# A change to a kernel

A Trainium2 kernel in Tile. Each change is traced through the code before it is run; then its result is given, and at the end why.

## The inputs

From the reference program:

~~~python
D_MODEL = 2048
BATCH = 1
SEQ = 256
DEPTH = 2
MIX_WIDTH = D_MODEL
GLA_HEADS = 8
GLA_DV = (MIX_WIDTH // 2) // GLA_HEADS
GLA_DK = GLA_DV // 2
GLA_GATE_RANK = 16
GLA_GATE_TAU = 16.0
GLA_CHUNK = 64
SB_HEADS = 8
SB_DH = (MIX_WIDTH // 2) // SB_HEADS
SB_BLOCK = 128
D_FF = 4 * D_MODEL
EPS = 1e-6
COL_SIZES = (
    GLA_HEADS * GLA_DK,
    GLA_HEADS * GLA_DK,
    GLA_HEADS * GLA_DV,
    GLA_HEADS * GLA_DV,
    GLA_GATE_RANK,
    SB_HEADS * SB_DH,
    SB_HEADS * SB_DH,
    SB_HEADS * SB_DH,
)
D_IN = sum(COL_SIZES)
COL_SPLITS = tuple(int(v) for v in np.cumsum(COL_SIZES)[:-1])
kernel_name = "hybrid_gla_stickbreaking_parallel_heads"
_drawn_inputs = setup_inputs
def setup_inputs(seed: int = 0) -> dict:
    key = jax.random.key(seed)
    ks = jax.random.split(key, 16)
    f32 = jnp.float32
    nrm = lambda k, shape, s: jax.random.normal(k, shape, f32) * s
    gain = lambda k, shape: 1.0 + 0.02 * jax.random.normal(k, shape, f32)
    return {
        "x": jax.random.normal(ks[0], (BATCH, SEQ, D_MODEL), f32),
        "attn_norm": gain(ks[1], (DEPTH, D_MODEL)),
        "w_in": nrm(ks[2], (DEPTH, D_MODEL, D_IN), D_MODEL ** -0.5),
        "w_gate_up": nrm(ks[3], (DEPTH, GLA_GATE_RANK, GLA_HEADS * GLA_DK), GLA_GATE_RANK ** -0.5),
        "b_gate": nrm(ks[4], (DEPTH, GLA_HEADS * GLA_DK), 0.1),
        "gla_out_norm": gain(ks[5], (DEPTH, GLA_DV)),
        "sb_q_norm": gain(ks[6], (DEPTH, SB_DH)),
        "sb_k_norm": gain(ks[7], (DEPTH, SB_DH)),
        "sb_out_norm": gain(ks[8], (DEPTH, SB_DH)),
        "w_o": nrm(ks[9], (DEPTH, MIX_WIDTH, D_MODEL), MIX_WIDTH ** -0.5),
        "mlp_norm": gain(ks[10], (DEPTH, D_MODEL)),
        "w_up": nrm(ks[11], (DEPTH, D_MODEL, D_FF), D_MODEL ** -0.5),
        "w_down": nrm(ks[12], (DEPTH, D_FF, D_MODEL), D_FF ** -0.5),
    }
def setup_inputs(seed=0):
    import zlib
    import numpy as np
    out = dict(_drawn_inputs(seed))
    spreads = {}
    factors = {'b_gate': 2.973,
     'gla_out_norm': 6.064,
     'sb_q_norm': 7.746,
     'sb_k_norm': 8.0,
     'sb_out_norm': 3.82}
    for name, (base, spread) in spreads.items():
        noise = np.random.default_rng([zlib.crc32(name.encode()), seed]).standard_normal(out[name].shape)
        drawn = base * np.exp(spread * noise) if base else spread * noise
        out[name] = __import__('jax').numpy.asarray(drawn.astype(out[name].dtype))
    for name, factor in factors.items():
        out[name] = (out[name] * factor).astype(out[name].dtype)
    return out
~~~

## The kernel

This version passes the check below. Parts that the changes do not touch are left out, as marked.

~~~python
import heapq
import math
from contextlib import ExitStack, nullcontext
import concourse.bass as bass
import concourse.tile as tile
from concourse import mybir
from concourse._compat import with_exitstack
from concourse.masks import make_identity
F32 = mybir.dt.float32
F32R = mybir.dt.float32r
BF16 = mybir.dt.bfloat16
AF = mybir.ActivationFunctionType
ALU = mybir.AluOpType
# ... lines 14 to 25 stand in the diff
D = 2048
T = 256
NT = T // P
KT = D // P
# ... lines 30 to 34 left out
RANK = 16
GATE_TAU = 16.0
NEG = -1e30
C_GQ, C_GK, C_GV, C_GG = 0, 512, 1024, 2048
C_LR = 3072
C_SQ, C_SK, C_SV = 3088, 4112, 5136
# ... lines 41 to 44 left out
    class Hold:
        def __init__(self, kind):
            self.kind = kind
            self.m = None
            self.left = 0
# ... lines 50 to 74 left out
    def take(self, kind, piece):
        hold = Plan.Hold(kind)
        piece.takes.append(hold)
        return hold
    def release(self, hold, *pieces):
        for p in Plan.flat(pieces):
            p.frees.append(hold)
            hold.left += 1
# ... lines 83 to 103 left out
        line = {
            e: [p for p in self.pieces if p.engine == e and not p.apart]
            for e in ("PE", "SP", "POOL")
        }
        free = dict.fromkeys(("PE", "SP", "POOL", "DVE", "ACT", "NONE"), 0.0)
        left = {p: len(p.deps) for p in self.pieces}
        at = dict.fromkeys(self.pieces, 0.0)
        ready = {"DVE": [], "ACT": [], "NONE": [], "APART": []}
# ... lines 112 to 201 left out
):
# ... lines 203 to 205 left out
    def nm(s):
        uid[0] += 1
        return f"{s}_{uid[0]}"
    cpool = ctx.enter_context(tc.tile_pool(name="const", bufs=1, side="right"))
    xpool = ctx.enter_context(tc.tile_pool(name="resid", bufs=1, side="right"))
    apool = ctx.enter_context(tc.tile_pool(name="acts", bufs=ACTS))
    ppool = ctx.enter_context(tc.tile_pool(name="parts", bufs=4))
    wpool = ctx.enter_context(tc.tile_pool(name="weights", bufs=3, side="right"))
    tpool = ctx.enter_context(tc.tile_pool(name="temps", bufs=2, side="right"))
    spool = ctx.enter_context(tc.tile_pool(name="stats", bufs=6, side="right"))
    pools = {}
    scopes = {}
    def open_scope(space, **want):
# ... lines 219 to 221 left out
        for key, bufs in want.items():
            pools[key] = es.enter_context(
                tc.tile_pool(
                    name=nm(key), bufs=bufs, reuse_waits="tile",
# ... lines 226 to 229 left out
    def act_tile(dt, shape=(P, 4, T)):
        return apool.tile(list(shape), dt, tag="act", name=nm("act"))
# ... lines 232 to 240 left out
    def tmp(tag, shape, dt=F32, bufs=2):
        pool = pools["att"] if tag in ATT else pools["mlp"] if tag in MLP else tpool
        return pool.tile(list(shape), dt, tag=tag, name=nm(tag), bufs=bufs)
    open_scope("psum", m=1)
    turn_of = [0]
    def t2_tile(hold=None, shape=(P, 512)):
        if hold is None:
            m = turn_of[0] = (turn_of[0] + 1) % T2
        else:
            m = hold.m
        return tpool.tile(list(shape), F32, tag=f"t2_{m}", name=nm("t"), bufs=1)
    def stat(n):
# ... lines 253 to 258 stand in the diff
    kc = {}
    def new_kdz():
        kdz["t"] = tmp("kdz", [P, 3, 512], bufs=1)
        nc.gpsimd.memset(kdz["t"], 0.0)
    def build_constants(holds):
        for key, shape, dt in (
# ... lines 265 to 299 left out
        kc["lrT"] = tmp("lrT", [RANK + 1, T], bufs=1)
        nc.gpsimd.memset(kc["lrT"], 1.0)
    NA = KT * DEPTH
    NB = NA + 4 * DEPTH
# ... lines 304 to 314 stand in the diff
            r += DEPTH * n
    def turn_gains(b):
        n = (NA, NB)[b]
        pg = ps_tile()
        nc.tensor.transpose(pg[:, :n], graw[b], ident[:n, :n])
        return nc.vector.tensor_copy(gcol[b], pg[:, :n]).ins
    def gain(key, l, k=0):
        b, r0, n = cols[key]
# ... lines 323 to 328 left out
    gqk = cpool.tile([P, DEPTH], F32, name="gqk")
# ... lines 330 to 344 left out
    def load_x(n, parts=1):
# ... lines 346 to 350 left out
    held = []
    newest = {}
    def after(n, fn):
        held.append((clock[0] + n, fn))
    def tick():
# ... lines 356 to 358 left out
            held.remove(h)
        with ExitStack() as es:
            for ins in newest.values():
# ... lines 362 to 384 stand in the diff
            return self.t[i]
        def parts(self, k):
            t = self.t[k // 2]
            return t[:, k % 2, 0, :], t[:, k % 2, 1, :]
        def both(self, k):
            return self.t[k // 2][:, k % 2].rearrange("p a t -> p (a t)")
# ... lines 391 to 397 stand in the diff
            a11, a21, a12, a22 = (t[:, k, r * P : (r + 1) * P] for k in range(2) for r in range(2))
            n = 4 if keep else 3
            e.append(t2_tile(hold)[:, : n * P].rearrange("p (k c) -> p k c", c=P))
            s = e[0][:, 3, :] if keep else a21
            nc.vector.tensor_tensor(e[0][:, 2, :], a21, a11, ALU.subtract)
            nc.vector.tensor_tensor(s, a21, a22, ALU.subtract)
            nc.vector.tensor_tensor(e[0][:, 0, :], a11, s, ALU.subtract)
# ... lines 405 to 415 stand in the diff
                nc.scalar.activation(d[:, :, 0, :], src, AF.Copy)
        def low():
            for d, src in todo:
                nc.vector.tensor_tensor(d[:, :, 1, :], src, f32(d[:, :, 0, :]), ALU.subtract)
        return sums, high, low
    def operand_parts(op, n, h2, key, l, place):
        i = 2 * n + h2
        got = []
# ... lines 424 to 451 left out
    turned0 = {}
    def norm_operand(op, n, key, l, between=None):
        both = [operand_parts(op, n, h2, key, l, ps_tile) for h2 in range(2)]
        got = None
        if between:
            for part in both:
                part[0]()
            got = between()
        for h2, (turn, high, low, scaled) in enumerate(both):
            i = 2 * n + h2
            if not between:
                turn()
            high()
            low()
            if fast(i):
                k = FAST.index(i)
                if k % 2 == 0:
                    turned0["t"] = act_tile(F32, (P, 2, 2, T))
                turned0[i] = turned0["t"][:, k % 2]
                after(1, lambda scaled=scaled, i=i: scaled(turned0[i]))
        return got
    def norm_squares(n, ssq, hold=None):
        junk = t2_tile(hold)
        for tt in range(NT):
# ... lines 476 to 478 left out
    def new_ssq():
        return spool.tile([P, NT, 4], F32, tag="ssq", name=nm("ssq"), bufs=2)
# ... lines 481 to 484 left out
    def weight_parts(w2d, r0, c0, kt, width, fine=False, halves=1, order=lambda k: None):
        full = 2048 // kt
        raw = wpool.tile([P, kt, full], F32, tag="raw", name=nm("raw"))
        src = w2d[r0 : r0 + kt * P, c0 : c0 + width].rearrange("(k p) n -> p k n", p=P)
        step = 1 if fine else kt // halves
        for s in range(0, kt, step):
            nc.sync.dma_start(raw[:, s : s + step, :width], src[:, s : s + step, :])
        for s in range(2):
            hk = kt // 2
            hi = ppool.tile([P, hk, full], F32R, tag="whi", name=nm("whi"), bufs=4)
            lo = ppool.tile([P, hk, full], F32R, tag="wlo", name=nm("wlo"), bufs=4)
            step = 1 if fine else hk
            for q in range(0, hk, step):
# ... lines 498 to 509 stand in the diff
                    ).ins
            yield hi, lo
    def first_unit(op, w2d, c0, width, hooks, order):
        acc = [new_bank(m) for m in (5, 7)]
        ahead = None
        for i in range(4):
            def prep(i):
                return list(weight_parts(
                    w2d, 4 * i * P, c0, 4, width, fine=i < 1, halves=2,
                    order=lambda k: order(i, k),
                ))
            parts = ahead or prep(i)
            for s, (whi, wlo) in enumerate(parts):
                for j in range(2):
                    k = 4 * i + 2 * s + j
                    xh, xl = op.parts(k)
                    for tt in range(NT):
# ... lines 527 to 532 left out
                        ).ins
# ... lines 534 to 538 left out
        return acc
    st = {}
# ... lines 541 to 552 stand in the diff
        load_x(n)
        with tc.issue_after(st["mm"]):
            norm_operand(hT, n, "attn", 0)
# ... lines 556 to 558 left out
        after((3, 5, 6, 7)[n], lambda n=n: norm_squares(n, ssq_first))
# ... lines 560 to 563 left out
    gv0 = act_tile(F32, (P, NT, 512))
# ... lines 565 to 569 left out
    DEEP = {"w": 3, "r": RAWS - 3, "p": 4, "q": RING - 4, "l": LOWS, "d": ADDS}
    plan = Plan()
    add, aside, take, release = plan.add, plan.aside, plan.take, plan.release
    free = {m: [] for m in range(1, 9)}
    banks = {}
    done, x_done, natural, last = {}, {}, {}, {}
    slots = {k: [] for k in DEEP}
    count = {"load": 0, "high": 0}
    opened = {"att": [], "mlp": []}
    using = {"att": [], "mlp": []}
    def kept():
        return Plan.Hold("act")
    def slot(kind):
        got = slots[kind]
        before = got[-DEEP[kind]] if len(got) >= DEEP[kind] else []
        got.append([])
        return before, got[-1]
    def lazy(make):
        box = []
        def get():
            if not box:
                box.append(make())
            return box[0]
        return get
    def full_tile():
        return lazy(lambda: act_tile(F32, (P, NT, 512)))
# ... lines 596 to 601 left out
        hold = take("t2", p)
        release(hold, p)
        return p
    def norm_end(ss, *deps):
        box = {}
        def total():
# ... lines 608 to 616 left out
        def __init__(self, l, kind, q=0, n2=0):
# ... lines 618 to 626 left out
        return u.kind in BIG and j in ADDED
    def by_columns(u, j):
        return added(u, j) and j == unit_order(u)[0][-1]
    def step_banks(u, j, is_fast):
        if added(u, j) and not by_columns(u, j):
            return ((2, 4, 3, 8),) * 2
        return ((2, 3), (5, 7), (1, 6), (4,)) if is_fast else ((2, 4), (3, 8))
    def weights(u, i):
        if u.kind == "o":
            src = w_o[u.l][2 * i * P : (2 * i + 2) * P, u.n2 * 1024 : (u.n2 + 1) * 1024]
        elif u.kind == "up":
# ... lines 638 to 644 stand in the diff
            src = w_down[u.l][r0 : r0 + 2 * P, u.n2 * 1024 : (u.n2 + 1) * 1024]
        return src.rearrange("(k p) n -> p k n", p=P)
    def raw_tile(kind):
        if kind == "r":
            return tmp("raw2", [P, 2, 1024], bufs=2)
        return wpool.tile([P, 2, 1024], F32, tag="raw", name=nm("raw"))
    def load(u, i):
        box = []
        kind = "r" if count["load"] % RAWS >= 3 else "w"
        count["load"] += 1
        def fn():
            box.append(raw_tile(kind))
            dst, src = box[0], weights(u, i)
# ... lines 658 to 665 left out
        before, readers = slot(kind)
        piece = add("SP", 2.9, fn, opened["mlp"] if kind == "r" else [], lag=LAND)
        piece.after = before
        return (lambda: box[0]), piece, readers
    def parts(src, readers, deps, n=2, by_dma=False, view=None, cols=None):
        box = {}
        kind = "p"
# ... lines 673 to 680 left out
        before, users = slot(kind)
# ... lines 682 to 712 left out
    def steps(u, op, j, is_fast, r, ld, readers):
        def blk(k, tt):
# ... lines 715 to 720 stand in the diff
        if not is_fast:
            by_dma = added(u, j)
            if by_dma and not by_columns(u, j):
                for k in range(2):
                    yield parts(lambda k=k: row(k), readers, ld, by_dma=True), [
                        (m, [(blk(k, tt), c)])
                        for c, ms in enumerate(((2, 4), (3, 8)))
                        for tt, m in enumerate(ms)
# ... lines 729 to 739 left out
        def first():
# ... lines 741 to 743 left out
        box = {}
        t13 = add("DVE", V2, first, ld, sums13[-1] if sums13 else [], opened["mlp"])
        t2 = vector(w(0, 1), lambda: box["13"][:, 0, :], w(1, 1), t13)
# ... lines 747 to 772 left out
    def made(op, i, get, tag, first, *source):
        box, holds = [], []
        is_fast = fast(i) if op.key != "mixed" else i < 2
        def part(k):
            if not box:
                box.extend(forms(op, i, get(), tag, holds[0] if holds else None))
            box[k]()
        e = add("DVE", 1.25, lambda: part(0), first) if is_fast else first
        b = add(
# ... lines 782 to 789 stand in the diff
        if is_fast:
            holds.append(take("t2", e))
        for hold in (*holds, *source):
            release(hold, low)
        return e, low
    def turned(n, h2, m, op, key, l, tag):
        turn, high, low, scaled = operand_parts(op, n, h2, key, l, lambda: new_bank(m))
        i = 2 * n + h2
# ... lines 798 to 807 left out
        free[m] = [b, c]
# ... lines 809 to 815 left out
        box = {}
# ... lines 817 to 850 left out
    def up_tail(u):
        box = {}
        into = u.kind not in ROWS
        norm = R[u.l]["up"] if into else R[u.l + 1]["in"]
        holds = {}
# ... lines 856 to 889 left out
        def turn(h):
            op = up.setdefault((u.l, u.q), Operand("up"))
            for i, m in enumerate(((5, 7), (1, 6))[h]):
# ... lines 893 to 909 left out
                sq = add("ACT", A1, square, a, box.get("sq"))
# ... lines 911 to 918 left out
    def big_unit(u, was, tail, after_tail):
        order, quick = unit_order(u)
# ... lines 921 to 928 left out
        raw = {j: load(u, j) for j in (range(8) if u.kind in BIG else dict.fromkeys(order))}
        for k, j in enumerate(order):
# ... lines 931 to 933 left out
            ready = done.get((u.kind if u.kind not in ROWS else "in", u.q, j))
            for m, blocks in prods:
                begin, end = m not in begun, last_use[m] == k
                begun.add(m)
                p[m] = add(
                    "PE", 3 * MM * len(blocks),
                    lambda a=(m, blocks, box, begin, end): product(*a),
                    h, lo, ready, free[m] if begin else [],
                )
                for tile_users in users:
# ... lines 944 to 951 stand in the diff
                n = 2 * was.n2 + k
                for h2 in range(2):
                    done["up", 0, 2 * n + h2] = turned(
                        n, h2, ((5, 7), (1, 6))[k][h2], hm, "mlp", u.l, "sxh"
                    )
            if 0 <= u.l < DEPTH - 1 and k < 2 and (u.at("down", 3, 1) or u.kind == "iv"):
# ... lines 958 to 964 stand in the diff
            for c, ms in enumerate(((2, 4), (3, 8))):
# ... lines 966 to 979 stand in the diff
            lds.append((box, piece, readers))
        hk = per // 2
        op = hN
        def view(t):
            return t.rearrange("p a (b n) -> p (a b) n", b=hk // 2)[:, :, :w]
        def mul(tt, m, box, i, k):
            if k == 0:
                banks[m] = new_bank(m)
# ... lines 988 to 995 left out
        for g, (raw, ld, readers) in enumerate(lds):
# ... lines 997 to 1014 left out
    def core(engine, length, fn, *deps, lag=0.0):
        p = add(engine, length, fn, *deps, opened["att"], lag=lag)
        using["att"].append(p)
        return p
    def between(length, fn, *deps):
        p = aside(length, fn, *deps, opened["att"])
        using["att"].append(p)
        return p
    def into_bank(length, fn, *deps):
        box = {}
        def run():
            box["ps"] = new_bank(box["hold"].m)
            fn(box["ps"])
        p = between(length, run, *deps)
        box["hold"] = take("bank", p)
        return p, (lambda: box["ps"]), box["hold"]
    def into(m):
        def place(length, fn, *deps):
            box = {}
            def run():
                box["ps"] = new_bank(m)
                fn(box["ps"])
            return aside(length, run, *deps, free[m]), (lambda: box["ps"]), m
        return place
    def done_with(place, *pieces):
        if isinstance(place, int):
# ... lines 1041 to 1050 stand in the diff
        return (lambda: box["rr"]), core("DVE", 0.72, lambda: box["parts"][2](), b)
    def mul_heads(dst, src, rr, nh):
        nc.vector.tensor_tensor(
            dst.rearrange("p (h d) -> p h d", d=P),
            src.rearrange("p (h d) -> p h d", d=P),
            rr.unsqueeze(2).to_broadcast([P, nh, P]),
            ALU.mult,
# ... lines 1058 to 1064 stand in the diff
            sq = lazy(lambda hold=hold: t2_tile(hold))
            def square(row=row, sq=sq):
                nc.scalar.activation(sq()[:, :w], row(), AF.Square)
            def total(i=i, sq=sq):
                nc.vector.tensor_reduce(
                    ss()[:, i * nh : (i + 1) * nh],
                    sq()[:, :w].rearrange("p (h d) -> p h d", d=P), AX.X, ALU.add,
# ... lines 1072 to 1081 stand in the diff
                ready,
# ... lines 1083 to 1088 stand in the diff
                for tt in range(NT):
                    nc.tensor.transpose(
                        pt[:, j * T + tt * P : j * T + (tt + 1) * P],
                        nat()[:, tt, (h + j) * P : (h + j + 1) * P], ident,
                    )
        a, pt, hold = into_bank(4 * TR, turn, *deps)
        def copy():
            nc.scalar.activation(
                dst()[:, h0 : h0 + 2, :], pt().rearrange("p (h t) -> p h t", t=T), AF.Copy,
                scale=1.0 if scale is None else scale(),
# ... lines 1099 to 1102 left out
    was_used = {}
    def scores(qT, kT, h, *deps):
# ... lines 1105 to 1119 left out
                        skip_group_check=True,
                    )
        def begin():
# ... lines 1123 to 1129 stand in the diff
        def zb():
            return z["b"][:, :T]
        def absolute():
            a = z["ha"] = tmp("ha", [P, W], bufs=1)
# ... lines 1134 to 1171 left out
        was_used.update(ha=[c], hh=[d])
        for hold in z["holds"]:
            release(hold, e)
        return first, e, (lambda: z["hA"])
    def sb_out(A, v, h, *deps):
        def outs(po):
            for j in range(2):
# ... lines 1179 to 1189 left out
                nc.tensor.matmul(
                    o1, A()[:, 2 * T + j * P : 2 * T + (j + 1) * P], v()[:, 1, sl],
                    start=False, stop=True, skip_group_check=True,
# ... lines 1193 to 1198 stand in the diff
        release(hold, a)
        return a, heads_norm([(o, a)], 512)
    def to_operand(op, i, o, gcol, turn_in, *deps, sums=False):
# ... lines 1202 to 1206 left out
        box = {}
        a, pt, hold = turn_in(4 * TR, turn, *deps)
# ... lines 1209 to 1227 left out
        op.holds["t", i] = take("act", b)
        c = done["o", 0, i] = add("DVE", 0.75, low, b)
        done_with(hold, b, c)
        using["att"].extend((b, c))
        return a
    def attend(l):
# ... lines 1234 to 1244 stand in the diff
            load_gate_up(l)
            if l == 0:
                load_small(small_hold)
        o = add("NONE", 0.0, begin, using["mlp"])
        small_hold = take("t2", o) if l == 0 else None
        using["att"] = []
        opened["att"] = [o]
        landed = add("NONE", 0.0, None, add("NONE", 0.0, None, o, lag=6.0))
        consts = core("DVE", 0.9, lambda: build_constants(spare), lag=9.0)
        spare = [take("t2", consts) for _ in range(2)]
        for hold in spare:
            release(hold, consts)
        for m in (2, 4, 3, 8):
            hold = Plan.Hold("bank")
# ... lines 1259 to 1267 stand in the diff
            ), landed)
            release(small_hold, a)
            def gains():
                nc.vector.tensor_copy(gcol[1], pg()[:, :NB])
                rq, rk = cols["sq"][1], cols["sk"][1]
                nc.vector.scalar_tensor_tensor(
                    gqk, gcol[1][:, rq : rq + DEPTH], 1.0 / math.sqrt(DV),
                    gcol[1][:, rk : rk + DEPTH], ALU.mult, ALU.mult,
# ... lines 1276 to 1278 left out
        def scaled(dst, m, c, w, tt):
            nc.scalar.activation(
                dst()[:, tt, c[0] : c[0] + w], banks[m][:, c[1] : c[1] + w], AF.Copy,
                scale=rst(tt),
            )
        def copies(dst, ms, p, c, w, hold_key, *deps):
            out, prev = [], []
            for tt, m in enumerate(ms):
                a = add(
                    "ACT", 0.2 + w * 9.4e-4,
                    lambda tt=tt, m=m: scaled(dst, m, c, w, tt), p[tt], norm["done"], prev, *deps,
                )
                if tt == 0 and hold_key:
                    holds[hold_key] = take("act", a)
                prev = [a]
                out.append(a)
            return out
        def rows(nat, c, w, deps):
# ... lines 1297 to 1299 left out
        qT = [lazy(lambda: act_tile(F32)) for _ in range(2)]
        kT = [lazy(lambda: act_tile(F32)) for _ in range(2)]
        turns = {}
        def turn_heads(key, nat, nat_hold, c, w, dst, h0, scale, deps, *more):
            muls = heads_norm(rows(nat, c, w, deps), w, *more)
            for i in range(0, w // P, 2):
                a, b = heads_turn(nat, c // P + i, dst, h0 + i, scale, muls, R["small"])
                if (key, "hold") not in turns:
                    turns[key, "hold"] = take("act", b)
                elif (key, "prev") in turns:
                    b.deps += turns[key, "prev"]
# ... lines 1311 to 1320 stand in the diff
                h = 2 * hp
                vsrc, vready, vhold = natural["iv", g]
                f, e, A = scores(
                    qT[g], kT[g], h, turns[("q", g), h], turns[("k", g), h], consts
                )
                for key in ("q", "k"):
                    release(turns[(key, g), "hold"], f)
                a, po, hold = sb_out(A, vsrc, h, e, vready)
                release(vhold, a)
                o = lazy(lambda: tmp("on", [P, 512], bufs=2))
                b, muls = normed(po, hold, o, a, was_used.get(("on", hp), []))
                was_used["on", hp] = [
                    to_operand(mixed, 4 + 2 * g + hp, o, lambda: gain("so", l), into_bank, muls)
                ]
                first[hp] = f
            return first
# ... lines 1337 to 1344 left out
                "DVE", 0.42, lambda: nc.vector.tensor_copy(kc["lrT"][:RANK, :], plr()[:RANK, :T]),
# ... lines 1346 to 1451 left out
                c = core("DVE", 0.69, lambda bs=bs, pt=pt: nc.vector.tensor_tensor(
                    got["ke"]()[:, bs, :], pt(), got["e"][1][:, bs, :], ALU.mult
                ), a, prev)
# ... lines 1455 to 1457 left out
                d = core("DVE", 0.69, lambda bs=bs, pt=pt: nc.vector.tensor_tensor(
                    got["kd"]()[:, bs, :], pt(), got["e"][2][:, bs, :], ALU.mult
                ), a)
# ... lines 1461 to 1477 left out
        def gla_pair(e, v, vc, *deps):
# ... lines 1479 to 1490 left out
            def chunks(psc):
                for n in range(4):
# ... lines 1493 to 1495 left out
                    nc.tensor.matmul(
                        psc[ps, tt * P : (tt + 1) * P], got["ke"]()[:, e, sl],
                        got["z", e // 2][:, e % 2, :, sl],
# ... lines 1499 to 1505 stand in the diff
                for n in (1, 2):
                    nc.vector.scalar_tensor_tensor(
                        S[:, n, :], S[:, n - 1, :], got["dec"][:, e, n : n + 1],
                        pu()[:, n * P : (n + 1) * P], ALU.mult, ALU.add,
# ... lines 1510 to 1530 left out
            def outs(po):
# ... lines 1532 to 1563 left out
        def gate(g, y, done_of, hold):
# ... lines 1565 to 1588 left out
            for hp in range(2):
                e = 2 * g + hp
                o, muls, ohold = ons[e]
                def gated(o=o, hp=hp):
                    o4 = o().rearrange("p (h t d) -> p h t d", h=2, t=NT)
                    for tt in range(NT):
                        c = hp * 2 * P
                        nc.vector.tensor_tensor(
                            o4[:, :, tt, :], o4[:, :, tt, :],
                            y()[:, tt, c : c + 2 * P].rearrange("p (h d) -> p h d", d=P),
                            ALU.mult,
                        )
                a = add("DVE", 0.85, gated, ends, muls)
                release(hold, a)
# ... lines 1603 to 1663 stand in the diff
                for tt, m in enumerate(bs):
                    free[m] = [gg[tt]]
                if g == 0:
                    close = add("NONE", 0.0, lambda: open_scope("sbuf", mlp=1), using["att"])
                    opened["mlp"] = [close]
                    for _ in range(4):
                        take("bank", close)
                gate(g, gt, gg, holds["gg", g])
    R = {l: {} for l in range(DEPTH)}
# ... lines 1673 to 1675 left out
    before = [add("PE", 12 * MM, None) for _ in range(5)]
# ... lines 1677 to 1682 left out
    gv_hold = kept()
    R[0]["in"] = norm_end(lambda: ssq_first, before)
    def copy_first(tt):
        nc.scalar.activation(gv0[:, tt, :], u0[tt], AF.Copy)
    gv_done = [
        add("ACT", A1, lambda tt=tt: copy_first(tt), before[-1]) for tt in range(NT)
    ]
# ... lines 1690 to 1696 stand in the diff
        for u in units:
            tail = (down_tail if u.kind in ("o", "down") else up_tail)(u)
            start = len(plan.pieces)
            big_unit(u, was, tail, after_tail)
            using["mlp"].extend(plan.pieces[start:])
            was, after_tail = u, tail
            if u.at("o", 0, 1):
                ss = lazy(new_ssq)
                R[u.l]["up"] = norm_end(ss, [squares(n, ss) for n in range(4)])
            if u.at("down", 3, 1) and u.l + 1 < DEPTH:
                ss = lazy(new_ssq)
                R[u.l + 1]["in"] = norm_end(ss, [squares(n, ss) for n in range(4)])
    run_units([Unit(-1, k) for k in ROWS], None)
    for l in range(DEPTH):
        mixed, hm = Operand("mixed"), Operand("hm")
        attend(l)
        for m in (2, 4, 3, 8):
            free[m] = opened["mlp"]
        using["mlp"] = []
        units = [Unit(l, "o", 0, n2) for n2 in range(2)]
        units += [Unit(l, k, q, n2) for q in range(4) for k in ("up", "down") for n2 in range(2)]
        if l + 1 < DEPTH:
            hN = Operand("hT")
# ... lines 1720 to 1726 stand in the diff
]
_OUTS = [((1, 256, 2048), "float32")]
# ... lines 1729 to 1754 left out
~~~

## The check

Each version is built for the chip and then run in the instruction-level simulator with its race detector on. The run must end, and the outputs must be finite and agree with the reference within bounds. A version can fail by a data race, a semaphore race, a deadlock, NaN or inf, wrong values, a read of memory that it has not written, or a refusal by the build. The simulator fills memory that was never written with NaN and refuses most reads of bytes that still belong to an earlier tile. Tile gives a tile its slot at its first write; tiles of one tag take their slots in the order in which the code first writes them, while other ready work may be reordered; a deadlock over slots is found when the kernel is built.

## Change 1, to the kernel above

~~~diff
--- before.py
+++ after.py
@@ -14,12 +14,13 @@
 AX = mybir.AxisListType
 P = 128
 EPS = 1e-6
-WARM0, WARM1 = 10, 5
+WARM0, WARM1 = 8, 13
 T2 = 5
+NORMS = 4
 STEPS = [0, 0, 1, 1, 1, 2, 3, 1, 3, 2, 3, 3, 4, 4, 5, 5, 6, 5, 5, 6, 6, 6, 7, 7]
 FAST = (1, 3, 5, 6)
 ADDED = (2, 7)
-ROWS = ("iv", "ik", "qk")
+ROWS = ("iv", "ik", "qk", "sq")
 BIG = ("up", "down") + ROWS
 ACTS = 17
 DEPTH = 2
@@ -253,6 +254,7 @@
         return spool.tile([P, n], F32, tag=f"st{n}", name=nm("st"))
     def f32(ap):
         return ap.bitcast(F32)
+    nc.scalar.preload_act_table_set("natural_log_exp_and_others")
     ident = cpool.tile([P, P], F32, name="ident")
     make_identity(nc, ident)
     kdz = {}
@@ -304,11 +306,11 @@
     graw = {}
     gcol = [cpool.tile([P, NA], F32, name="gcol_a"), cpool.tile([P, NB], F32, name="gcol_b")]
     cols = {}
-    def load_gains(b, srcs, hold=None, queue=None):
+    def load_gains(b, srcs, hold=None):
         r = 0
         graw[b] = t2_tile(hold)[: (NA, NB)[b], :P]
         for key, src, n in srcs:
-            (queue or nc.sync).dma_start(
+            nc.sync.dma_start(
                 graw[b][r : r + DEPTH * n, :], src.rearrange("l (k p) -> (l k) p", p=P)
             )
             cols[key] = (b, r, n)
@@ -362,23 +364,24 @@
                 es.enter_context(tc.issue_after(ins))
             for h in due:
                 h[1]()
-    def inv_rms_parts(ss, n, width):
-        v, y, t, t2, rr = stat(n), stat(n), stat(n), stat(n), stat(n)
+    def inv_rms_parts(ss, n, width, own=None):
+        y, t = own or (stat(n), stat(n))
         def mean():
-            nc.vector.tensor_scalar(v, ss, 1.0 / width, EPS, ALU.mult, ALU.add)
+            nc.vector.tensor_scalar(ss, ss, 1.0 / width, EPS, ALU.mult, ALU.add)
         def root():
-            nc.scalar.activation(y, v, AF.Ln)
+            nc.scalar.activation(y, ss, AF.Ln)
             nc.scalar.activation(y, y, AF.Exp, scale=-0.5)
         def step():
             nc.vector.tensor_tensor(t, y, y, ALU.mult)
-            nc.vector.scalar_tensor_tensor(t2, t, -0.5, v, ALU.mult, ALU.mult)
-            nc.vector.scalar_tensor_tensor(rr, t2, 1.5, y, ALU.add, ALU.mult)
-        return rr, (mean, root, step)
+            nc.vector.scalar_tensor_tensor(t, t, -0.5, ss, ALU.mult, ALU.mult)
+            nc.vector.scalar_tensor_tensor(y, t, 1.5, y, ALU.add, ALU.mult)
+        return y, (mean, root, step)
     class Operand:
         def __init__(self, key):
             self.key = key
             self.t = {}
             self.x = {}
+            self.fourth = []
             self.holds = {}
         def pair(self, i):
             self.t[i] = act_tile(F32R, (P, 2, 2, T))
@@ -391,7 +394,7 @@
     def fast(i):
         return i in FAST
     def forms(op, i, t, tag, hold):
-        keep = tag is None
+        keep = op.key == "hT"
         e = []
         todo = []
         def sums():
@@ -405,11 +408,13 @@
             nc.vector.tensor_tensor(e[0][:, 1, :], a12, e[0][:, 0, :], ALU.subtract)
         def high():
             if e:
+                op.x[i] = tmp(tag, [P, 3, 2, P], F32R, bufs=len(FAST))
+                todo.append((op.x[i], e[0][:, :3]))
                 if keep:
-                    op.x[i] = act_tile(F32R, (P, 4, 2, P))
-                else:
-                    op.x[i] = tmp(tag, [P, 3, 2, P], F32R, bufs=len(FAST))
-                todo.append((op.x[i], e[0]))
+                    if not op.fourth:
+                        op.fourth.append(act_tile(F32R, (P, len(FAST), 2, P)))
+                    f = FAST.index(i)
+                    todo.append((op.fourth[0][:, f : f + 1], e[0][:, 3:]))
             if i not in op.t:
                 todo.append((op.pair(i), t))
             for d, src in todo:
@@ -498,12 +503,8 @@
                 r = raw[:, s * hk + q : s * hk + q + step, :width]
                 h = hi[:, q : q + step, :width]
                 dep = order(s * hk + q)
-                if fine and s == 0:
-                    with tc.issue_after(st["first"]):
-                        newest["hi"] = nc.vector.tensor_copy(h, r).ins
-                else:
-                    with tc.issue_after(dep) if dep else nullcontext():
-                        newest["hi"] = nc.scalar.activation(h, r, AF.Copy).ins
+                with tc.issue_after(dep) if dep else nullcontext():
+                    newest["hi"] = nc.scalar.activation(h, r, AF.Copy).ins
                 with tc.issue_after(st["first"]) if fine else nullcontext():
                     newest["lo"] = nc.vector.tensor_tensor(
                         lo[:, q : q + step, :width], r, f32(h), ALU.subtract
@@ -541,12 +542,10 @@
     his = []
     hT = Operand("hT")
     ssq_first = new_ssq()
-    load_gains(0, (("attn", attn_norm, KT),), queue=nc.scalar)
-    nc.scalar.preload_act_table_set("natural_log_exp_and_others")
     load_x(0, parts=2)
+    load_gains(0, (("attn", attn_norm, KT),))
     wait_on_x(WARM0)
-    st["first"] = turn_gains(0)
-    norm_operand(hT, 0, "attn", 0)
+    st["first"] = norm_operand(hT, 0, "attn", 0, lambda: turn_gains(0))
     wait_on_x(WARM1)
     hooks = {}
     def next_x(n):
@@ -638,7 +637,7 @@
             c0 = u.q * 2048 + u.n2 * 1024
             src = w_up[u.l][2 * i * P : (2 * i + 2) * P, c0 : c0 + 1024]
         elif u.kind in ROWS:
-            c0 = {"iv": C_SV, "ik": C_SK, "qk": C_GQ}[u.kind]
+            c0 = {"iv": C_SV, "ik": C_SK, "qk": C_GQ, "sq": C_SQ}[u.kind]
             src = w_in[u.l + 1][2 * i * P : (2 * i + 2) * P, c0 : c0 + 1024]
         else:
             r0 = u.q * 2048 + 2 * i * P
@@ -715,6 +714,9 @@
             sl = slice(tt * P, (tt + 1) * P)
             return lambda: (op.t[j][:, k, 0, sl], op.t[j][:, k, 1, sl])
         def ext(i):
+            if i == 3:
+                f = FAST.index(j)
+                return lambda: (op.fourth[0][:, f, 0, :], op.fourth[0][:, f, 1, :])
             return lambda: (op.x[j][:, i, 0, :], op.x[j][:, i, 1, :])
         def row(k):
             return r()[:, k, :].rearrange("p (c n) -> p c n", c=2)
@@ -782,8 +784,8 @@
             "ACT", A1 * (2 if is_fast else 1), lambda: part(1), e,
             opened["mlp"] if is_fast and tag else [],
         )
-        if is_fast and tag is None:
-            op.holds["x", i] = take("act", b)
+        if is_fast and op.key == "hT" and "fourth" not in op.holds:
+            op.holds["fourth"] = take("act", b)
         if ("t", i) not in op.holds:
             op.holds["t", i] = take("act", b)
         low = add("DVE", 1.1 if is_fast else V1, lambda: part(2), b)
@@ -944,8 +946,8 @@
                     tile_users.append(p[m])
                 if final and ("t", j) in op.holds:
                     release(op.holds["t", j], p[m])
-                if u.kind == "qk" and ("x", j) in op.holds:
-                    release(op.holds["x", j], p[m])
+                if u.kind == ROWS[-1] and j in quick and m == 5:
+                    release(op.holds["fourth"], p[m])
             if k < 2 and was and was.kind == "up":
                 after_tail[2](k)
             if k < 2 and was and was.kind == "o":
@@ -958,7 +960,7 @@
                 n = k + 2 * (u.kind == "iv")
                 for h2 in range(2):
                     done["in", 0, 2 * n + h2] = turned(
-                        n, h2, ((5, 7), (1, 6))[k][h2], hN, "attn", u.l + 1, None
+                        n, h2, ((5, 7), (1, 6))[k][h2], hN, "attn", u.l + 1, "sxh"
                     )
             if k == max(last_use[m] for m in (5, 7, 1, 6)):
                 tail[0](p)
@@ -966,14 +968,23 @@
                 if k == max(last_use[m] for m in ms):
                     tail[1](c, p)
     def narrow(l, c0, w, ms):
+        from_lr = w % P
         per = 8 if w == 256 else 4
         lds = []
         for i in range(KT // per):
             box = []
             def fn(i=i, box=box):
                 box.append(raw_tile("w").rearrange("p a (b n) -> p (a b) n", b=per // 2))
-                src = w_in[l][per * i * P : per * (i + 1) * P, c0 : c0 + w]
-                nc.sync.dma_start(box[0][:, :, :w], src.rearrange("(k p) n -> p k n", p=P))
+                rows = w_in[l][per * i * P : per * (i + 1) * P]
+                nc.sync.dma_start(
+                    box[0][:, :, : w - from_lr],
+                    rows[:, c0 : c0 + w - from_lr].rearrange("(k p) n -> p k n", p=P),
+                )
+                if from_lr:
+                    nc.sync.dma_start(
+                        box[0][:, :, w - from_lr : w],
+                        rows[:, C_LR : C_LR + from_lr].rearrange("(k p) n -> p k n", p=P),
+                    )
             before, readers = slot("w")
             piece = add("SP", 2.9, fn, lag=LAND)
             piece.after = before
@@ -1041,10 +1052,14 @@
             free[place] = list(pieces)
         else:
             release(place, *pieces)
-    def inv_rms(ss, n, width, *deps):
+    def norm_tile(key, hold, n):
+        tile_ = spool.tile([P, 8], F32, tag=f"{key}{hold.m}", name=nm("st"), bufs=1)
+        return tile_[:, :n]
+    def inv_rms(ss, n, width, hold, *deps):
         box = {}
         def mean():
-            box["rr"], box["parts"] = inv_rms_parts(ss(), n, width)
+            own = norm_tile("ny", hold, n), norm_tile("nt", hold, n)
+            box["rr"], box["parts"] = inv_rms_parts(ss(), n, width, own)
             box["parts"][0]()
         a = core("DVE", 0.16, mean, *deps)
         b = core("ACT", 0.42, lambda: box["parts"][1](), a)
@@ -1058,7 +1073,8 @@
         )
     def heads_norm(rows, w, *deps):
         nh = w // P
-        ss = lazy(lambda: stat(len(rows) * nh))
+        slot_hold = Plan.Hold("norm")
+        ss = lazy(lambda: norm_tile("ns", slot_hold, len(rows) * nh))
         got = []
         for i, (row, dep) in enumerate(rows):
             hold = Plan.Hold("t2")
@@ -1072,10 +1088,11 @@
                 )
             a = core("ACT", 0.2 + w * 8.3e-4, square, dep, *deps)
             a.takes.append(hold)
-            got.append(core("DVE", 0.14 + w * 1.06e-3, total, a))
+            got.append(core("DVE", 0.14 + w * 1.06e-3, total, a, got))
             release(hold, got[-1])
-        rr, ready = inv_rms(ss, len(rows) * nh, P, got)
-        return [
+        got[0].takes.append(slot_hold)
+        rr, ready = inv_rms(ss, len(rows) * nh, P, slot_hold, got)
+        muls = [
             core(
                 "DVE", 0.15 + w * 1.06e-3,
                 lambda i=i, row=row: mul_heads(row(), row(), rr()[:, i * nh : (i + 1) * nh], nh),
@@ -1083,6 +1100,8 @@
             )
             for i, (row, _) in enumerate(rows)
         ]
+        release(slot_hold, muls)
+        return muls
     def heads_turn(nat, h, dst, h0, scale, *deps):
         def turn(pt):
             for j in range(2):
@@ -1123,7 +1142,7 @@
             z["a"], z["b"] = (new_bank(hold.m) for hold in z["holds"])
             products(z["a"], z["b"])
         W = 3 * T
-        first = between(1.5, begin, *deps)
+        first = between(1.5, begin, *deps, was_used.get("outs", [])[-2:-1])
         z["holds"] = [take("bank", first), take("bank", first)]
         def za():
             return z["a"]
@@ -1193,6 +1212,7 @@
                 )
         a, po, hold = into_bank(1.4, outs, *deps)
         was_used["hA"] = [a]
+        was_used.setdefault("outs", []).append(a)
         return a, po, hold
     def normed(po, hold, o, *deps):
         a = core("ACT", 0.6, lambda: nc.scalar.activation(o(), po(), AF.Copy), *deps)
@@ -1234,11 +1254,11 @@
         wl = w_in[l]
         norm = R[l]["in"]
         rst = lambda tt: norm["rr"][:, tt : tt + 1]
-        kinds = [("ua", 0), ("ub", 0), ("uq", 0)]
-        kinds += [("gv", g) for g in range(2) if l or g] + [("gg", 0), ("gg", 1)]
+        g0 = 0 if l else 1
+        kinds = [("va", g0), ("vb", g0)] + [("gv", 1)] * (g0 == 0) + [("gg", 0), ("gg", 1)]
         ms = [((1, 6), (5, 7))[(len(kinds) - 1 - i) % 2] for i in range(len(kinds))]
-        c0 = {"ua": C_LR, "ub": C_SQ + 2 * P, "uq": C_SQ + 512, "gv": C_GV, "gg": C_GG}
-        wide = {"ua": RANK + 2 * P, "ub": 2 * P}
+        c0 = {"va": C_GV, "vb": C_GV + 2 * P, "gv": C_GV, "gg": C_GG}
+        wide = {"va": 2 * P + RANK, "vb": 2 * P}
         p = {}
         def begin():
             open_scope("sbuf", att=1)
@@ -1259,9 +1279,7 @@
             hold.m = m
             add("NONE", 0.0, None, free[m]).gives = [hold]
         got = {}
-        nat = {k: full_tile() for k in ("a", "q")}
         holds = {}
-        v = {}
         if l == 0:
             a, pg, hold = into_bank(0.15, lambda pg: nc.tensor.transpose(
                 pg[:, :NB], graw[1], ident[:NB, :NB]
@@ -1311,10 +1329,12 @@
                 turns[key, "prev"] = [b]
                 turns[key, h0 + i] = b
                 release(nat_hold, a)
-        def keys(g, *more):
+        gq = lambda: gqk[:, l : l + 1]
+        def keys_queries(g, *more):
             src, ready, hold = natural["ik", g]
             turn_heads(("k", g), src, hold, 0, 512, kT[g], 0, None, ready, *more)
-        gq = lambda: gqk[:, l : l + 1]
+            src, ready, hold = natural["sq", g]
+            turn_heads(("q", g), src, hold, 0, 512, qT[g], 0, gq, ready, *more)
         def head_group(g):
             first = {}
             for hp in range(2):
@@ -1499,7 +1519,9 @@
                         start=(tt == 0), stop=True, skip_group_check=True,
                     )
             a, pu, hold = into_bank(0.8, states, got["kz", 0], got["kz", 1], *deps)
-            c, psc, chold = into_bank(0.6, chunks, got["k", e // 2], got["qz", e // 2])
+            c, psc, chold = into_bank(
+                0.6, chunks, got["k", e // 2], got["qz", 0], got["qz", 1]
+            )
             def carry():
                 S = box["S"] = tmp("S", [P, 3, P], bufs=2)
                 nc.vector.tensor_copy(S[:, 0, :], pu()[:, :P])
@@ -1603,61 +1625,64 @@
                 release(ohold, to_operand(
                     mixed, e, o, lambda: gain("gla", l), into((5, 7)[hp]), a, sums=e < 2
                 ))
+        vt = {}
+        if l == 0:
+            v0 = lazy(lambda: tmp("v4", [P, NT, 512], bufs=2))
+            va = []
+            for tt in range(NT):
+                va.append(core("ACT", 0.68, lambda tt=tt: nc.scalar.activation(
+                    v0()[:, tt, :], gv0[:, tt, :], AF.Copy, scale=rst(tt)
+                ), norm["done"], gv_done, va))
+            release(gv_hold, va)
+            vt[0] = v0, va
+        keys_queries(0)
+        f = head_group(0)
+        keys_queries(1, f[1])
+        def gla_pairs(g):
+            for hp in range(2):
+                gla_pair(2 * g + hp, vt[g][0], hp * 2 * P, vt[g][1])
         for (kind, g), bs in zip(kinds, ms):
             p = narrow(l, c0[kind] + 512 * g, wide.get(kind, 512), bs)
-            if kind == "ua":
+            if kind == "va":
                 def low_rank(tt, m):
                     if tt == 0:
                         got["lr"] = tmp("lr", [P, NT, RANK], bufs=1)
                     nc.vector.tensor_scalar(
-                        got["lr"][:, tt, :], banks[m][:, :RANK], rst(tt), None, ALU.mult
+                        got["lr"][:, tt, :], banks[m][:, 2 * P : 2 * P + RANK], rst(tt), None,
+                        ALU.mult,
                     )
                 lr = []
                 for tt, m in enumerate(bs):
                     lr = [core("DVE", 0.23, lambda tt=tt, m=m: low_rank(tt, m), p[tt], norm["done"], lr)]
-                qa = copies(nat["a"], bs, p, (0, RANK), 2 * P, "a")
+                vn = lazy(lambda: tmp("v4", [P, NT, 512], bufs=2))
+                first = copies(vn, bs, p, (0, 0), 2 * P, None, opened["att"], vt[0][1] if l == 0 else [])
+                using["att"].extend(first)
                 for tt, m in enumerate(bs):
-                    free[m] = [qa[tt], lr]
-                keys(0)
-                turn_heads(("q", 0), nat["a"], holds["a"], 0, 2 * P, qT[0], 0, gq, qa)
+                    free[m] = [first[tt], lr]
                 rows_done = gate_rows(lr)
                 gd = [gates(0, rows_done)]
                 gd.append(gates(1, rows_done, gd[0][0]))
                 for b in range(2):
                     got["dec", b] = gd[b][2]
-            elif kind == "ub":
-                qb = copies(nat["a"], bs, p, (2 * P, 0), 2 * P, None, qa)
+                gla_ready(gd, f[1])
+                head_group(1)
+                if l == 0:
+                    gla_pairs(0)
+            elif kind == "vb":
+                rest = copies(vn, bs, p, (2 * P, 0), 2 * P, None, first)
+                using["att"].extend(rest)
                 for tt, m in enumerate(bs):
-                    free[m] = [qb[tt]]
-                turn_heads(("q", 0), nat["a"], holds["a"], 2 * P, 2 * P, qT[0], 2, gq, qb)
-                f = head_group(0)
-                keys(1, f[1])
-                gla_ready(gd, f[1])
-            elif kind == "uq":
-                qq = copies(nat["q"], bs, p, (0, 0), 512, "q")
-                for tt, m in enumerate(bs):
-                    free[m] = [qq[tt]]
-                turn_heads(("q", 1), nat["q"], holds["q"], 0, 512, qT[1], 0, gq, qq)
-                if l == 0:
-                    v0 = lazy(lambda: tmp("v4", [P, NT, 512], bufs=2))
-                    va = []
-                    for tt in range(NT):
-                        va.append(core("ACT", 0.68, lambda tt=tt: nc.scalar.activation(
-                            v0()[:, tt, :], gv0[:, tt, :], AF.Copy, scale=rst(tt)
-                        ), norm["done"], gv_done, va))
-                    release(gv_hold, va)
-                    v[0] = v0, va
-                    for hp in range(2):
-                        gla_pair(hp, v0, hp * 2 * P, va)
-                f = head_group(1)
+                    free[m] = [rest[tt]]
+                vt[g] = vn, rest
+                gla_pairs(g)
             elif kind == "gv":
-                vt = lazy(lambda: tmp("v4", [P, NT, 512], bufs=2))
-                vv = copies(vt, bs, p, (0, 0), 512, None, opened["att"])
+                vg = lazy(lambda: tmp("v4", [P, NT, 512], bufs=2))
+                vv = copies(vg, bs, p, (0, 0), 512, None, opened["att"], vt[0][1])
                 using["att"].extend(vv)
                 for tt, m in enumerate(bs):
                     free[m] = [vv[tt]]
-                for hp in range(2):
-                    gla_pair(2 * g + hp, vt, hp * 2 * P, vv)
+                vt[g] = vg, vv
+                gla_pairs(g)
             else:
                 gt = full_tile()
                 gg = copies(gt, bs, p, (0, 0), 512, ("gg", g))
@@ -1690,7 +1715,7 @@
     free[5], free[7] = [gv_done[0]], [gv_done[1]]
     hN = hT
     for k, i in enumerate(FAST):
-        e, done["in", 0, i] = made(hT, i, lambda i=i: turned0[i], None, before[-2])
+        e, done["in", 0, i] = made(hT, i, lambda i=i: turned0[i], "sxh", before[-2])
         release(turned_holds[k // 2], e)
     def run_units(units, was):
         after_tail = None
@@ -1720,7 +1745,7 @@
             units += [Unit(l, k) for k in ROWS]
         run_units(units, None)
     with tc.manual_schedule(engines=MANUAL):
-        plan.run({"bank": [], "act": range(ACTS - 11), "t2": range(T2)})
+        plan.run({"bank": [], "act": range(ACTS - 11), "t2": range(T2), "norm": range(NORMS)})
 _INS = [
     "x", "attn_norm", "w_in", "w_gate_up", "b_gate", "gla_out_norm", "sb_q_norm",
     "sb_k_norm", "sb_out_norm", "w_o", "mlp_norm", "w_up", "w_down",
~~~

### Trace

1. The hunks, in order.
 - Constants: `WARM0, WARM1`, a new `NORMS = 4`, and `ROWS` gains `"sq"`.
 - The ACT table preload moves up front. `load_gains` loses `queue` and now runs after `load_x(0)`.
 - `inv_rms_parts` works in place on `ss`, `y`, `t`.
 - `forms`: `op.x` becomes `[P,3,2,P]` from tag `sxh`. The fourth form of every fast block shares one act tile, `op.fourth`.
 - `weight_parts`: every `hi` goes to ACT. The first operand uses the `between` branch.
 - `weights`: column start for `sq`. `steps.ext(3)` reads `fourth`. `made` and `big_unit` take and release the `fourth` hold.
 - `narrow`: two DMAs when `w % P` is non-zero.
 - `inv_rms` and `heads_norm`: tiles tagged `ns/ny/nt{m}` under a `norm` hold.
 - `scores`: one more dependency. `chunks`: waits on both `qz`.
 - `attend`: kinds become `va`, `vb`, `gv`, `gg`. q comes from `natural["sq", g]`.
 - The tag of the first `made` calls, and the new `norm` entry in `plan.run`.

2. Columns. `sq` reads 3088 to 4112, which ends at `C_SK` = 4112. The splits in `w_in` give 512, 512, 1024, 1024, 16, so sq starts at 3088. `iv` ends at 6160 = `D_IN`. All are in range.

3. `inv_rms_parts` in place: v = ss/width + EPS is written to `ss`; y = exp(-0.5 ln v); t = y·y; t = (t·-0.5)·v; y = (t+1.5)·y. The old code had the same formula with separate tiles. Each output covers exactly its input elements and the operands are [P,n] fp32 in SBUF. Could `ss` be needed later as the raw sum? In `heads_norm` it is the private `ns` tile. The `norm_end` body is left out.

4. `forms`, key `hT`. `e[0]` has n = 4, so `e[0][:, :3]` is [P,3,P] against `op.x[i][:, :, 0, :]` = [P,3,P]. `e[0][:, 3:]` is [P,1,P] against `fourth[:, f:f+1][:, :, 0, :]` = [P,1,P]. `low` subtracts with the same shapes. For i = 1, 3, 5, 6, f = 0, 1, 2, 3. `ext(3)` reads `op.fourth[0][:, f, 0/1, :]` with the same f. For `hm`, `keep` is false as before, since its tag was a name. The a21 block of an `hT` pair stays intact because `s` is `e[0][:, 3, :]`. `fourth` is 4·2·128·4 = 4096 bytes, the size of an act slot (4·256·4).

5. Who else holds `sxh`? It has `bufs=len(FAST)` = 4, and each operand writes four tiles. The `sxh` tiles of `hT` of layer 0 are last read in the row units, whose pieces are in `using["mlp"]`, on which the next scope waits. In the layer transition `hm` is last read in the up units of q = 3. `hN` writes are made in `down 3 1` and `iv`, later in the PE line. The initial `made` has `opened["mlp"]` empty, but `load` uses `raw2` under the same `opened["mlp"]` condition in those units. The lines that would open that first scope are left out.

6. Act slots, 17 in all. Before the plan: 8 pairs, `gv0` and 2 turned tiles = 11, matching `ACTS - 11` = 6 free. After the turned tiles go, 8 are free. `fourth` takes 1; `iv`, `ik`, `qk` take 6 if each unit keeps two natural tiles; `sq` takes 2. That is 9 against 8. Is this a deadlock? `release(op.holds["fourth"], p[m])` runs in the `sq` unit for quick j at m == 5, before the tail that makes the last natural tile. So 8 fit. Which bank's product reads the fourth form is left out. If another bank read it, Tile would still hold the slot until the real reader ended.

7. Act slots at the start of `attend(0)`: 8 + 8 + `gv0` = 17, none free. `va` copies `gv0` to `v4` with no act hold and does `release(gv_hold, va)`: one free. `kT[0]` takes it. `release(nat_hold, a)` on both transposes frees `ik,0`; `qT[0]` takes that; `sq,0` is freed. If q goes first the order mirrors this. The transposes need banks only, so the natural tile is released without waiting for the act copy: two turns × two pieces fit the four banks. After f[1], `kT[0]` and `qT[0]` are free and group 1 repeats the pattern. For layer 1 there is no `gv0`: 8 + 8 = 16, one free. If the `gg` copy takes the spare slot first, the `gg 1` narrow releases the `hT` pairs, so that closes too.

8. `norm` holds. `got[0].takes.append(slot_hold)` precedes the lazy `ss()`, which is first called in the `total` piece; `got[1]` now depends on `got[0]`, so the tile exists with its m set. In `got.append(core(..., a, got))` the call ends before the append, so a piece does not depend on itself. `va.append(core(..., va))` has the same form. n is at most 2·4 = 8, the tile's width. `release(slot_hold, muls)` ends the life of `ny`; `ns` and `nt` are last read in the step before. Can the holds lock against `t2`? A second row's square wants a `t2` slot while first totals want a norm slot. Only four two-row norms exist per layer for q and k, and groups 0 and 1 are separated by f[1], so at most two of them coincide. Five `t2` slots blocked behind four busy norms does not arise from these.

9. `narrow` with w = 272: `from_lr` = 16, per = 4, box view [P,4,512]. DMA one fills 0:256 from `C_GV + 512g`, DMA two fills 256:272 from `C_LR`. For w = 256 and 512 `from_lr` = 0 and the slice is the whole of w. `low_rank` reads 256:272, `copies` reads 0:256. `free[m] = [first[tt], lr]` covers both readers. `vb` reads 0:256 of its bank into 256:512 of `vn`. All 512 columns are therefore written before `gla_pairs(g)`, which waits on `rest`, and `rest` waits on `first`.

10. Kinds. l = 0: va1, vb1, gg0, gg1 on (5,7), (1,6), (5,7), (1,6). l = 1: va0, vb0, gv1, gg0, gg1 on (1,6), (5,7), (1,6), (5,7), (1,6). `gg 0` on (5,7) and `gg 1` on (1,6) are the old positions. `v4` has two bufs: l = 0 uses `v0` and `vn`, l = 1 `vn` and `vg`. All four pairs exist before `gate`. `gla_ready(gd, f[1])` precedes every `gla_pair`, so both `("qz", b)` keys should be set; its body is left out.

11. `scores`: `[-2:-1]` of a list of 0 or 1 gives nothing; with two entries it gives the first. Every such dependency points backwards, so no cycle forms.

12. Start-up. The `between` branch runs both `turn()`s, then `turn_gains(0)`, then `high()` and `low()`. `cols["attn"]` is set by `load_gains` before, and `gcol[0]` is written before the scaled reads. This needs three live PSUM tiles from `ps_tile`, whose rotation is left out. With only two banks it would lock, since `high` reads `gcol`. The chip has 8 banks and this unit accumulates in 5 and 7 plus few more, so room for three is likely. `hi` on ACT is an ordinary fp32 to fp32r copy as elsewhere. The Trainium skill's "ScalarE activation tables" page says a function missing from the active set gives garbage, but the moved preload names the Ln/Exp set and still comes before every ACTIVATE.

13. Weighing. No race, no unwritten read and no index fault was found. The riskiest new access is the shared act budget around `fourth` and `sq`, closed by the release at m == 5 and by `release(gv_hold, va)`. The residual risk is a slot or bank deadlock in unseen lines (`ps_tile`, the tails for `sq`). The forecast is a pass.

Verdict before the run: it passes the check (chance of passing: 77 in 100).

### Result

The version passed the check. It also gave the right result on a Trainium2 chip.

## Why change 1 passed

A near version deadlocked:

~~~text
DeadlockException: Deadlock detected!
Tile raw_613_3090 (needed by I-3091, InstDMACopy from kernel.py::663) is waiting for a slot of tag 'raw' of pool 'weights' (bufs=3); all of that tag's slots are held by raw_504_2543, raw_529_2654, raw_606_3059.
Tile st_577_2894 (needed by I-2915, InstTensorTensor from kernel.py::374) is waiting for a slot of tag 'st4' of pool 'stats' (bufs=6); all of that tag's slots are held by st_565_2852, st_570_2871, st_573_2878, st_574_2884, st_576_2893, st_578_2899.
If the tiles on a line above must be live at the same time, raise bufs= for their tag or give some of them another tag.
[cut]
~~~

From that version to this one:

~~~diff
--- before.py
+++ after.py
@@ -17,4 +17,5 @@
 WARM0, WARM1 = 8, 13
 T2 = 5
+NORMS = 4
 STEPS = [0, 0, 1, 1, 1, 2, 3, 1, 3, 2, 3, 3, 4, 4, 5, 5, 6, 5, 5, 6, 6, 6, 7, 7]
 FAST = (1, 3, 5, 6)
@@ -364,6 +365,6 @@
             for h in due:
                 h[1]()
-    def inv_rms_parts(ss, n, width):
-        y, t = stat(n), stat(n)
+    def inv_rms_parts(ss, n, width, own=None):
+        y, t = own or (stat(n), stat(n))
         def mean():
             nc.vector.tensor_scalar(ss, ss, 1.0 / width, EPS, ALU.mult, ALU.add)
@@ -1052,8 +1053,12 @@
         else:
             release(place, *pieces)
-    def inv_rms(ss, n, width, *deps):
+    def norm_tile(key, hold, n):
+        tile_ = spool.tile([P, 8], F32, tag=f"{key}{hold.m}", name=nm("st"), bufs=1)
+        return tile_[:, :n]
+    def inv_rms(ss, n, width, hold, *deps):
         box = {}
         def mean():
-            box["rr"], box["parts"] = inv_rms_parts(ss(), n, width)
+            own = norm_tile("ny", hold, n), norm_tile("nt", hold, n)
+            box["rr"], box["parts"] = inv_rms_parts(ss(), n, width, own)
             box["parts"][0]()
         a = core("DVE", 0.16, mean, *deps)
@@ -1069,5 +1074,6 @@
     def heads_norm(rows, w, *deps):
         nh = w // P
-        ss = lazy(lambda: stat(len(rows) * nh))
+        slot_hold = Plan.Hold("norm")
+        ss = lazy(lambda: norm_tile("ns", slot_hold, len(rows) * nh))
         got = []
         for i, (row, dep) in enumerate(rows):
@@ -1083,8 +1089,9 @@
             a = core("ACT", 0.2 + w * 8.3e-4, square, dep, *deps)
             a.takes.append(hold)
-            got.append(core("DVE", 0.14 + w * 1.06e-3, total, a))
+            got.append(core("DVE", 0.14 + w * 1.06e-3, total, a, got))
             release(hold, got[-1])
-        rr, ready = inv_rms(ss, len(rows) * nh, P, got)
-        return [
+        got[0].takes.append(slot_hold)
+        rr, ready = inv_rms(ss, len(rows) * nh, P, slot_hold, got)
+        muls = [
             core(
                 "DVE", 0.15 + w * 1.06e-3,
@@ -1094,4 +1101,6 @@
             for i, (row, _) in enumerate(rows)
         ]
+        release(slot_hold, muls)
+        return muls
     def heads_turn(nat, h, dst, h0, scale, *deps):
         def turn(pt):
@@ -1737,5 +1746,5 @@
         run_units(units, None)
     with tc.manual_schedule(engines=MANUAL):
-        plan.run({"bank": [], "act": range(ACTS - 11), "t2": range(T2)})
+        plan.run({"bank": [], "act": range(ACTS - 11), "t2": range(T2), "norm": range(NORMS)})
 _INS = [
     "x", "attn_norm", "w_in", "w_gate_up", "b_gate", "gla_out_norm", "sb_q_norm",
~~~

The easiest place to break was the small per-head norm statistics. `heads_norm` overlaps for k, q, stick-breaking outputs and GLA outputs. In the near version each such norm drew its sum, `y` and `t` from `stat(n)`, whose tag `st{n}` has six slots for each size n, and nothing in the plan counted them. The two-row k and q norms have n = 8 and use `st8`; the one-row norms of width 512, such as those of the stick-breaking outputs, have n = 4 and share `st4`.

The message shows the result: `st_577_2894`, needed by an `InstTensorTensor`, waits for tag `st4` while six others hold all slots, `st_578_2899` among them. That is likely `t`, first written by `nc.vector.tensor_tensor(t, y, y, ALU.mult)`, with the sums and `y` tiles of this norm and of others in the slots. The `raw` line is likely a consequence.

This version makes a norm claim a numbered slot first: `got[0].takes.append(slot_hold)`, with `"norm": range(NORMS)` in `plan.run`. The slot gives `ns`, `ny` and `nt` tiles, each `bufs=1` with tag `f"{key}{hold.m}"`, so sum, `y` and `t` come together. `release(slot_hold, muls)` returns it only after the last read of `y`. The second total depends on the first through `got`, so the first writer has `m`.

The rule, that a tile gets its slot at its first write and a cycle is found at build, comes from the stated check and the message. The kernel before the change also used `stat(n)`, six tiles per norm; its norm order likely protected it.

The trace in hindsight. Step 8 decided it: it followed the claim, the order of the totals and the release. Its limit on coinciding two-row norms stands, because (k,0), (q,0) and (k,1), (q,1) are separated by f[1]; one-row norms hold no norm slot while waiting for `t2`.

Step 13 is false where it says "The riskiest new access is the shared act budget around `fourth` and `sq`". The near version failed on `st4`, and the edits between the two concern that statistics storage. Step 3 noted the separate tiles but not the shared six-slot tag.

Steps 6 and 12 rested on left-out lines (`ps_tile`, the bank that reads the fourth form), and step 5 on the first `mlp` scope. The result settles those doubts for this build. Step 7 left out the act slots that the `mixed` pairs take; the pass covers that too.

To carry over. When a change reorders work that draws several short-lived tiles per task from one tag, count how many tasks can be half done at once, and check that the tag's `bufs=` covers all their tiles, or that a plan hold reserves every tile of a task before its first write and is released after its last use.
